# A change to a kernel

A Trainium2 kernel in raw Bass. Each change is traced through the code before it is run; then its result is given, and at the end why.

## The inputs

From the reference program:

~~~python
D_MODEL = 1024
BATCH = 1
SEQ = 256
DEPTH = 2
DEC_BATCH = 8
DEC_SEQ = 1
PAST_LEN = 2048
PAGE_SIZE = 128
D_A = D_MODEL // 2
H_A = 4
DK_A = D_A // H_A
DV_A = D_A // H_A
D_B = D_MODEL // 2
NB_B = 4
BS_B = D_B // NB_B
CONV_W = 4
RG_C = 8.0
H_C = 4
D_C = D_MODEL // 2
DK_C_TOT = D_MODEL // 4
DK_C = DK_C_TOT // H_C
DV_C = D_C // H_C
GATE_RANK = 16
GLA_TAU = 16.0
CHUNK = 64
FFN_DIM = 2816
N_SUB = 3
EPS = 1e-6
IN_SPLITS = (D_A, D_A, D_A, D_A, D_B, D_B, DK_C_TOT, DK_C_TOT, D_C, D_C, GATE_RANK, D_MODEL, D_MODEL, D_MODEL)
N_IN = sum(IN_SPLITS)
kernel_name = 'hybrid_hgrn2_rglru_gla_macaron_adaln_step'
_drawn_inputs = setup_inputs
def setup_inputs(seed: int = 0) -> dict:
    key = jax.random.key(seed)
    ks = iter(jax.random.split(key, 40))
    nrm = lambda shape, s: s * jax.random.normal(next(ks), shape, jnp.float32)
    a0 = jax.random.uniform(next(ks), (DEPTH, D_B), jnp.float32, minval=0.9, maxval=0.999)
    return {
        'x_prompt': nrm((BATCH, SEQ, D_MODEL), 1.0),
        'x_sample': nrm((DEC_BATCH, DEC_SEQ, D_MODEL), 1.0),
        'c_prompt': nrm((BATCH, D_MODEL), 1.0),
        'c_sample': nrm((DEC_BATCH, D_MODEL), 1.0),
        'state_hgrn': nrm((DEPTH, DEC_BATCH, H_A, DK_A, DV_A), 1.0),
        'state_conv': nrm((DEPTH, DEC_BATCH, CONV_W - 1, D_B), 1.0),
        'state_rglru': nrm((DEPTH, DEC_BATCH, D_B), 0.5),
        'state_gla': nrm((DEPTH, DEC_BATCH, H_C, DK_C, DV_C), 1.0),
        'w_ada': nrm((DEPTH, D_MODEL, N_SUB * 3 * D_MODEL), D_MODEL ** -0.5),
        'b_ada': nrm((DEPTH, N_SUB * 3 * D_MODEL), 0.02),
        'norm_gain': 1.0 + nrm((DEPTH, N_SUB, D_MODEL), 0.02),
        'w_ffn_in': nrm((DEPTH, 2, D_MODEL, 2 * FFN_DIM), D_MODEL ** -0.5),
        'w_ffn_out': nrm((DEPTH, 2, FFN_DIM, D_MODEL), FFN_DIM ** -0.5),
        'w_in': nrm((DEPTH, D_MODEL, N_IN), D_MODEL ** -0.5),
        'hgrn_lb_logits': nrm((DEPTH, D_A), 0.1),
        'hgrn_norm': 1.0 + nrm((DEPTH, DV_A), 0.02),
        'conv_w': nrm((DEPTH, CONV_W, D_B), CONV_W ** -0.5),
        'conv_b': nrm((DEPTH, D_B), 0.02),
        'rg_wa': nrm((DEPTH, NB_B, BS_B, BS_B), BS_B ** -0.5),
        'rg_ba': nrm((DEPTH, D_B), 0.02),
        'rg_wx': nrm((DEPTH, NB_B, BS_B, BS_B), BS_B ** -0.5),
        'rg_bx': nrm((DEPTH, D_B), 0.02),
        'rg_lambda': jnp.log(a0) - jnp.log1p(-a0),
        'gla_w_alpha': nrm((DEPTH, GATE_RANK, DK_C_TOT), GATE_RANK ** -0.5),
        'gla_b_alpha': nrm((DEPTH, DK_C_TOT), 0.02),
        'gla_norm': 1.0 + nrm((DEPTH, DV_C), 0.02),
        'w_br_a': nrm((DEPTH, D_A, D_MODEL), D_A ** -0.5),
        'w_br_b': nrm((DEPTH, D_B, D_MODEL), D_B ** -0.5),
        'w_br_c': nrm((DEPTH, D_C, D_MODEL), D_C ** -0.5),
        'w_out': nrm((DEPTH, D_MODEL, D_MODEL), D_MODEL ** -0.5),
        'final_norm': 1.0 + nrm((D_MODEL,), 0.02),
    }
def setup_inputs(seed=0):
    import zlib
    import numpy as np
    out = dict(_drawn_inputs(seed))
    spreads = {}
    factors = {'hgrn_norm': 4.955,
     'conv_b': 2.745,
     'rg_ba': 8.0,
     'rg_bx': 7.784,
     'gla_b_alpha': 4.283,
     'gla_norm': 5.151,
     'final_norm': 2.765}
    for name, (base, spread) in spreads.items():
        noise = np.random.default_rng([zlib.crc32(name.encode()), seed]).standard_normal(out[name].shape)
        drawn = base * np.exp(spread * noise) if base else spread * noise
        out[name] = __import__('jax').numpy.asarray(drawn.astype(out[name].dtype))
    for name, factor in factors.items():
        out[name] = (out[name] * factor).astype(out[name].dtype)
    return out
~~~

## The kernel

This version passes the check below. Parts that the changes do not touch are left out, as marked.

~~~python
import concourse.bass as bass
from concourse import mybir
from contextlib import ExitStack
F = mybir.dt.float32
FR = mybir.dt.float32r
I32 = mybir.dt.int32
ACT = mybir.ActivationFunctionType
ALU = mybir.AluOpType
P = 128
D = 1024
KT = D // P
T, NB = 256, 8
NT = T + NB
# ... lines 14 to 18 left out
SLOTS, RAW, LOOK, UC = 4, 6, 3, 1024
# ... lines 20 to 67 left out
def ring_order():
    out, before = {}, None
    for l, f, b0, places in RING_STAGES:
        start = unit_at(l, f"in{f}", 0)
        for j, at in enumerate(places):
            for i in range(RING):
                if j:
                    after = places[j - 1] + 10 + i * (at - places[j - 1] - 5) // RING
# ... lines 76 to 88 left out
HEAD_AT = {'A': {'sq': 51, 'ms': 52, 'root': 54, 'inverse': 54, 'spread': (55, 56), 'scaled': (56, 58), 'high': 59, 'low': 59}, 'C': {'sq': 57, 'ms': 59, 'root': 62, 'inverse': 62, 'spread': (64, 67), 'scaled': (64, 67), 'high': 67, 'low': 67}}
# ... lines 90 to 163 left out
def trunk(nc, x_prompt, x_sample, c_prompt, c_sample, state_hgrn, state_conv, state_rglru, state_gla,
# ... lines 165 to 168 left out
    with ctx:
        def sem(name):
            return ctx.enter_context(nc.semaphore(name))
        def sb(name, shape, dt=F, c=ctx):
            return c.enter_context(nc.sbuf_tensor(name, shape, dt))
        raw = sb("raw", [P, RAW, UC])
        whi = sb("whi", [P, SLOTS, UC], FR)
        wlo = sb("wlo", [P, SLOTS, UC], FR)
        x = sb("x", [P, KT, NT])
        hH = sb("hH", [P, KT, NT], FR)
# ... lines 179 to 237 left out
        qA, kA = sb("qA", [P, 4, NT], c=c2), sb("kA", [P, 4, NT], c=c2)
        ca = sb("ca", [P, NT], c=c2)
        B, Q, K = {"A": bA, "C": bC}, {"A": qA, "C": qC}, {"A": kA, "C": kC}
        YH = {"a": yH[:, 0:4], "b": yH[:, 4:8], "c": zH[:, 0:4]}
        YL = {"a": yL[:, 0:4], "b": yL[:, 4:8], "c": zL[:, 0:4]}
        flat = lambda t_: t_[:, :, :].rearrange("p k t -> p (k t)")
        O = {"A": Q["A"], "C": V["C"]}
        VT = {"A": VTA, "C": flat(V["A"])[:, 0:D].rearrange("p (t n) -> p t n", t=2)}
        KTT = {"A": flat(K["A"])[:, 0:D].rearrange("p (t n) -> p t n", t=2),
               "C": flat(K["C"])[:, 0:512].rearrange("p (t n) -> p t n", t=2)}
        both_c = X["C"][:, :, :, :].rearrange("p a k t -> p (a k t)")
        stF = {"A": both_c[:, 0:512].rearrange("p (h v) -> p h v", h=H),
               "C": both_c[:, 512:1024].rearrange("p (h v) -> p h v", h=H)}
        vb = X["A"][:, 0].rearrange("p k t -> p (k t)")[:, 0:NB * P]
        DEC = {"A": X["A"][:, 1, :, 0:T], "C": X["C"][:, 1, :, 0:T]}
        crow, hrow = X["A"][0:24, 0, 0:2].rearrange("p k t -> p (k t)"), X["A"][0:NB, 1, 0:2].rearrange("p k t -> p (k t)")
        gate_c = [sg[:, 0], sg[:, 1], X["A"][:, 1, 2], X["A"][:, 1, 3], XB[:, 0], XB[:, 1], XB[:, 2], XB[:, 3]]
        BK = [ctx.enter_context(nc.psum_tensor(f"bank{i}", [P, 512], F)) for i in range(8)]
        AUX = BK[4:]
        vd = nc.dram_tensor("v_rows", [NL, 2, H, NB, P], F).ap()
        landed = [sem(f"landed{i}") for i in range(RAW)]
        ring_in = sem("ring_in")
        first_in = [sem(f"first_in{i}") for i in range(len(FIRST_GROUPS))]
        hi_done = sem("hi_done")
        lo_done = sem("lo_done")
        unit_done = sem("unit_done")
        evac = {"A": sem("evac_act"), "V": sem("evac_dve")}
        PER = {}
        S = {}
        def event(name, per=1):
            S[name], PER[name] = sem(name), per
        for name, per in (
                ("ada_used", 8), ("ada_turned", 1), ("mod_ready", 1), ("sq_ready", 3 * KT), ("ms_done", 3), ("root_done", 3),
                ("xn_ready", 12), ("G_ready", 3), ("h_p", 12), ("h_s", 3), ("h_hi", 12), ("h_lo", 12),
                ("hid_hi", 2 * FT), ("hid_lo", 2 * FT), ("x_ready", 3 * KT),
                ("u_s", 3 * 3), ("u_hi", 3 * (KT + 3)), ("u_lo", 3 * KT), ("shift_hi", 3), ("s_hi", 3), ("s_lo", 3), ("te_s", HY // 2), ("sil_done", HY // 2), ("hid_f", HY // 2),
                ("fb", 8), ("fb_s", 8), ("conv_base", 4),
                ("root_q", 3), ("rec_q", 3), ("spread_q", 3), ("sq_sum", 3),
                ("rowsT", 1), ("rows_evac", 1),
                ("ca_mm", 1), ("ca_done", 1), ("C_alpha", 1), ("C_z", 1), ("A_abs", 1), ("A_ln", 1), ("A_ls", 1), ("A_f", 1), ("A_ek", 1), ("A_k", 1),
                ("C_abs", 1), ("C_ln", 1), ("C_ls", 1), ("C_f", 1),
                ("A_up", 9), ("A_mm", 9), ("A_sc", 9), ("C_up", 9), ("C_mm", 9), ("C_sc", 9),
                ("A_vT", 1), ("A_vTe", 1), ("C_vT", 2), ("C_vTe", 2), ("A_qs", 1), ("C_qs", 1),
                ("rg_u", 1),
                ("conv", 1), ("conv_hi", 1), ("conv_lo", 1), ("rg_mm", 6), ("rg_tanh", 1), ("rg_nt", 1),
                ("rg_sqrt", 1), ("yb", 1), ("yb_hi", 1), ("yb_lo", 1), ("tailT", 1), ("tail_evac", 1),
                ("A_o", 1), ("A_oe", 1), ("C_o", 1), ("C_oe", 1),
                ("A_kT", 1), ("A_kTe", 1), ("C_kT", 1), ("C_kTe", 1),
                ("A_S", 1), ("A_Se", 1), ("C_S", 1), ("C_Se", 1),
                ("v_rows", 2), ("kv", 6), ("st_f", 6), ("st_new", 6), ("so", 6), ("so_T", 6), ("soe", 6),
                ("A_sq", 1), ("A_w", 1), ("A_ms", 1), ("A_root", 1), ("A_rec", 1), ("A_spread", 2), ("A_y", 2), ("A_hi", 1),
                ("A_lo", 1), ("C_sq", 1), ("C_w", 1), ("C_ms", 1), ("C_root", 1), ("C_rec", 1), ("C_spread", 2), ("C_y", 2),
                ("C_hi", 1), ("C_lo", 1),
                ("br_sum", 16), ("g_tanh", 12), ("m_hi", 8), ("m_low", 6), ("m_lo", 2)):
            event(name, per)
        st_in = [sem(f"st_in{i}") for i in range(2)]
        st_out = [sem(f"st_out{i}") for i in range(2)]
        fin_out = sem("fin_out")
# ... lines 296 to 301 stand in the diff
        dve_seq = sem("dve_seq")
        act_seq = sem("act_seq")
        set_load = [sem(f"set_load{i}") for i in range(3)]
        set_pool, set_pe, set_dve, set_act = (sem(n) for n in ("set_pool", "set_pe", "set_dve", "set_act"))
        fin_dve, fin_act, fin_pe, y_out = (sem(n) for n in ("fin_dve", "fin_act", "fin_pe", "y_out"))
        def wait(eng, name, L, i=0):
            eng.wait_ge(S[name], L * PER[name] + i + 1)
        def bc(ap, shape):
            return ap.broadcast_to(shape)
        def unit(L, stage, k):
            return L * UNITS + BASE[stage] + k
        def raw_of(kind, n):
            return LOAD_AT[(kind, n)] % RAW
        def has_landed(eng, kind, n):
            c = LOAD_AT[(kind, n)]
            eng.wait_ge(landed[c % RAW], (c // RAW + 1) * 16)
        def load(sp, kind, n, dst, src):
            c = LOAD_AT[(kind, n)]
            if c >= RAW:
                was, m = LOADS[c - RAW]
                if was == "m":
                    sp.wait_ge(lo_done, m + 1 + SLOTS)
                else:
                    sp.wait_ge(S["ada_used"], m + 1)
            sp.dma_start(dst, src).then_inc(landed[c % RAW], 16)
        def cols_of(n):
            n %= UNITS
            for stage in ("out0", "out1"):
                if BASE[stage] <= n < BASE[stage] + U_OUT:
                    return OUT_K[(n - BASE[stage]) % 3] * P
            if BASE["mix"] <= n < BASE["mix"] + U_MIX:
                return 512 if MIX[n - BASE["mix"]][0] == "rg" else UC
            return UC
        def split_hi(act, n):
            if n >= NL * UNITS:
                return
            s, r, w = n % SLOTS, raw_of("m", n), cols_of(n)
            has_landed(act, "m", n)
            act.wait_ge(unit_done, n + 1)
            nc.scalar.activation(whi[:, s, 0:w], raw[:, r, 0:w], ACT.Copy).then_inc(hi_done, 1)
        def split_lo(dve, n):
            if n >= NL * UNITS:
                return
            s, r, w = n % SLOTS, raw_of("m", n), cols_of(n)
            dve.wait_ge(hi_done, n + 1)
            nc.vector.tensor_tensor(wlo[:, s, 0:w], raw[:, r, 0:w], whi[:, s, 0:w].bitcast(F),
                                    ALU.subtract).then_inc(lo_done, 1)
        def unit_ready(pe, n):
            pe.wait_ge(lo_done, n + 1 + SLOTS)
        def unit_used(eng, n):
            eng.wait_ge(unit_done, n + 1 + SLOTS)
        def group_done(eng, L, stage, g):
            g += G_BASE[(L, stage)]
            e = EV[g]
            eng.wait_ge(evac[e], ev_count(e, g + 1))
        def u_of(L, sub):
            return (L, sub - 1) if sub else (L - 1, 2)
        def early_of(L, f):
# ... lines 360 to 364 left out
        def mm3(out, s, col, rh, rl, start, stop):
            a, b = whi[:, s, col:col + P], wlo[:, s, col:col + P]
# ... lines 367 to 400 left out
        def _(sp):
# ... lines 402 to 424 left out
                s = raw_of("m", n)
                if kind == "in":
                    c = COLS[what] + j * P
                    dst, src = r3(raw[:, s], KT), w_in[L, :, c:c + P]
                elif kind == "rg":
                    w = rg_wa if what == "wa" else rg_wx
                    load(sp, "m", n, r3(raw[:, s, 0:512], 4), w[L].rearrange("n k j -> k n j"))
                    return
                elif kind == "br":
                    w = {"a": w_br_a, "b": w_br_b, "c": w_br_c}[what]
                    dst, src = r3(raw[:, s], 4), w[L, :, j * 256:(j + 1) * 256]
                else:
                    dst, src = r3(raw[:, s], KT), w_out[L, :, j * P:(j + 1) * P]
                load(sp, "m", n, dst, src.rearrange("(k p) n -> p k n", p=P))
            def ring_load(n, before, first_of):
                b, i = n // 8, n % 8
                l, k = ADA_BLOCKS[b]
                if before is None:
                    sp.wait_ge(S["ada_used"], FIRST)
                else:
                    sp.wait_ge(S["ada_used"], 8 * before + i + 1)
                if first_of is not None and first_of != (0, 0):
                    sp.wait_ge(unit_done, SLOTS + unit(first_of[0], f"in{first_of[1]}", 0 if i < 4 else HY))
                sp.dma_start(ring[:, i], w_ada[l, i * P:(i + 1) * P, k * D:(k + 1) * D]).then_inc(ring_in, 16)
            for n in range(13):
                ada_load(n)
            in_load(0, 0, 0)
            for n in range(13, FIRST):
                ada_load(n)
            for kind, n in LOADS[1:]:
                if kind == "a":
                    ada_load(n)
                    continue
                L, k = n // UNITS, n % UNITS
                if k < BASE["out0"]:
                    in_load(L, 0, k)
                elif k < BASE["mix"]:
                    out_load(L, 0, k - BASE["out0"])
                elif k < BASE["in1"]:
                    mix_load(L, k - BASE["mix"])
                elif k < BASE["out1"]:
                    in_load(L, 1, k - BASE["in1"])
                else:
                    out_load(L, 1, k - BASE["out1"])
                for args in RING_LOADS.get(n, ()):
                    ring_load(*args)
            for t in range(2):
                for half in range(2):
                    if half:
                        sp.wait_ge(fin_dve, 3 + t)
                    else:
                        sp.wait_ge(fin_act, KT + 4 + t)
                    sp.dma_start(y_p[0, t * P:(t + 1) * P, half * 512:half * 512 + 512],
                                 stage[:, t, half * 512:half * 512 + 512]).then_inc(y_out, 16)
            sp.wait_ge(fin_act, KT + 6)
            sp.wait_ge(fin_dve, 5)
            sp.dma_start(y_s[:, 0, :], xc[0:NB, 0, :]).then_inc(y_out, 16)
# ... lines 482 to 488 stand in the diff
                    mm(bank[:, c:c + T], ones[:, 0:P], ones[:, :], start=True, stop=True)
            pe.wait_ge(set_load[2], 48)
            for k in range(KT):
                last = tr(AUX[2][:, k * 9:k * 9 + 9], xc[0:9, 1, k * P:(k + 1) * P], ident[0:9, 0:9])
            last.then_inc(set_pe, 1)
            pe.wait_ge(set_load[1], 32)
            for t in range(2):
                for k in range(KT):
                    last = tr(BK[2 * t + k // 4][:, (k % 4) * P:(k % 4 + 1) * P],
                              stage[:, t, k * P:(k + 1) * P], ident[:, :])
            last.then_inc(set_pe, 1)
            for k in range(KT):
                last = tr(AUX[3][:, k * 8:k * 8 + 8], xc[0:8, 0, k * P:(k + 1) * P], ident[0:8, 0:8])
            last.then_inc(set_pe, 1)
            pe.wait_ge(set_dve, 1)
            def ada_units(n0, count):
                for n in range(n0, n0 + count):
                    b, kt = n // 8, n % 8
                    ps = ada_bank(b)
                    if kt == 0 and ADA_BEFORE[b] is not None:
                        wait(pe, "ada_turned", 0, ADA_BEFORE[b])
                    if n < FIRST:
                        pe.wait_ge(first_in[FIRST_OF[n]], 16 * len(FIRST_GROUPS[FIRST_OF[n]]))
                        tile = first[:, n, :]
                    elif b in RING_OF:
                        if kt == 0:
                            pe.wait_ge(ring_in, 16 * RING * (RING_OF[b] + 1))
                        tile = ring[:, kt, :]
                    else:
                        has_landed(pe, "a", n)
                        tile = raw[:, raw_of("a", n), :]
                    src = tile.rearrange("p (b j i) -> p j b i", j=4, i=32)
                    for j in range(4):
                        last = mm(ps[32 * j:32 * j + 32, 0:256].rearrange("p (b i) -> p b i", i=32),
                                  cst[:, kt], src[:, j], start=(kt == 0), stop=(kt == KT - 1))
                    last.then_inc(S["ada_used"], 1)
            def ada_group(L, stage, k):
                if (L, stage, k) in ADA_FIRST:
                    ada_units(*ADA_FIRST[(L, stage, k)])
            def add_squares(k):
                wait(pe, "sq_ready", 0, k)
                for j in range(4):
                    last = mm(AUX[3][32 * j:32 * j + 32, 0:NT // 4], ones[:, 0:32],
                              tmp[:, k, NT // 4 * j:NT // 4 * (j + 1)], start=(k == 0), stop=(k == KT - 1))
                if k == KT - 1:
                    last.then_inc(S["ms_done"], 1)
            def square_sums(L, sub):
                b = sub + 2 if sub == 0 else sub - 1
                wait(pe, "sq_sum", L if sub else L - 1, b)
                for k in (0,) + tuple(range(SUMMED[b], KT)):
                    if k:
                        wait(pe, "sq_ready", L, sub * KT + k)
                    last = mm(AUX[3][:, 0:NT], ones[:, 0:P], tmp[:, k], start=(k == 0), stop=(k == KT - 1))
                last.then_inc(S["ms_done"], 1)
            def final_sums():
                wait(pe, "sq_sum", NL - 1, 2)
                mm(AUX[3][:, 0:NT], ones[:, 0:P], tmp[:, 0], start=True, stop=False)
                wait(pe, "sq_ready", NL, KT - 2)
                mm(AUX[3][:, 0:NT], ones[:, 0:P], tmp[:, KT - 2], start=False, stop=True).then_inc(S["ms_done"], 1)
            def spread_root(L, sub):
                wait(pe, "rec_q", L, sub)
                for j in range(4):
                    last = mm(AUX[3][:, 128 + NT // 4 * j:128 + NT // 4 * (j + 1)], bc(ident[:, 32 * j:32 * j + 1], [P, P]),
                              rq[:, :], start=True, stop=True)
                last.then_inc(S["spread_q"], 1)
# ... lines 554 to 559 stand in the diff
                if f == 1:
                    wait(pe, "tail_evac", L)
                    wait(pe, "ada_turned", 0, ADA_BLOCKS.index((L, 7)))
                for k in range(U_IN):
                    n = unit(L, si, k)
                    unit_ready(pe, n)
                    b = (k + 3 * f) % 4
                    if k >= 4:
                        group_done(pe, L, si, k - 4)
                    elif f == 1 and b < 3:
                        group_done(pe, L, "mix", last_on_bank(b))
                    elif f == 0 and L:
                        group_done(pe, L - 1, "out1", 4 + (b + 1) % 4)
                    for kt in range(KT):
                        if k < first:
                            if k == 0:
                                ul, ub = u_of(L, 2 * f)
                                wait(pe, "u_lo", ul, ub * KT + U_LAST[kt])
                            if k < EM:
                                last = mm3(BK[b][:, 0:UW], n % SLOTS, kt * P, uH[:, kt], uL[:, kt], kt == 0, kt == KT - 1)
                            else:
                                if k == EM and kt == 0:
                                    wait(pe, "s_lo", L, 2 * f)
                                last = mm3(BK[b][:, 0:EW], n % SLOTS, kt * P, eH[:, kt, 0:EW], eL[:, kt, 0:EW],
                                           kt == 0, kt == KT - 1)
                            if k == 0 and kt == 5:
                                square_sums(L, 2 * f)
                            continue
                        if (L, f, k) == (0, 0, 0):
                            pe.wait_ge(set_dve, 2 + KT + 1 + kt + 1)
                        elif k == first and kt % 2 == 0:
                            wait(pe, "h_lo", L, f * 8 + kt // 2)
                        last = mm3(BK[b][:, 0:NT], n % SLOTS, kt * P, hH[:, kt], hL[:, kt], kt == 0, kt == KT - 1)
                    last.then_inc(unit_done, 1)
                    ada_group(L, si, k)
                for k in range(U_OUT):
                    n = unit(L, so, k)
                    t, part = k // 3, k % 3
                    unit_ready(pe, n)
                    if k < 3:
                        wait(pe, "hid_lo", L, f * FT + (7, 15, FT - 1)[k])
                    if part == 0:
                        group_done(pe, L, *((so, t - 4) if t >= 4 else (si, U_IN - 4 + t)))
                    for i in range(OUT_K[part]):
                        kt = part * 8 + i
                        last = mm3(in_bank(f, t)[:, 0:NT], n % SLOTS, i * P, hidH[:, kt], hidL[:, kt],
                                   kt == 0, kt == FT - 1)
                    last.then_inc(unit_done, 1)
                    if part == 1 and t in (4, 7) and (L, f) == (NL - 1, 1):
                        for i in range(t - 4 if t == 4 else 4, min(t, KT - 1)):
                            final_T(i)
                        if t == 7:
                            final_sums()
                    ada_group(L, so, k)
            def final_T(k):
                pe.wait_ge(fin_act, k + 1)
                for t in range(2):
                    bank = AUX[k // 4] if t == 0 else (AUX[2], BK[3])[k // 4]
# ... lines 618 to 621 left out
            def ca_sums(L):
                pe.wait_ge(alpha_in, (L + 1) * 80)
                for j in range(4):
                    for kt in (2 * j, 2 * j + 1):
                        last = mm(AUX[3][32 * j:32 * j + 32, 0:NT], wca[:, kt, :], tmp[:, kt], start=(kt % 2 == 0),
                                  stop=(kt % 2 == 1))
                last.then_inc(S["ca_mm"], 1)
            def alpha(L):
                wait(pe, "ca_done", L)
                pe.wait_ge(set_pool, 4)
                for jj in range(2):
                    last = mm(AUX[2][:, jj * 256:jj * 256 + 256], wal[:, jj * P:(jj + 1) * P],
                              ca[:, 0:256], start=True, stop=True)
                for jj in range(2):
                    last = mm(AUX[3][:, jj * 8:jj * 8 + 8], wal[:, jj * P:(jj + 1) * P],
                              ca[:, 256:264], start=True, stop=True)
                last.then_inc(S["C_alpha"], 1)
            def level(L, br, li):
# ... lines 640 to 651 left out
                for tile in range(2):
                    if m == 128 and tile == 1:
                        continue
                    for h in range(H):
# ... lines 656 to 665 left out
                        if m < 32:
                            w = 16 if m else 32
                            for c in range(4):
# ... lines 669 to 673 left out
                                last = mm(out, k_[:, r_], q_c, start=True, stop=True)
                            continue
                        if m < 128:
                            for c in range(0, P, 2 * m):
                                last = mm(AUX[bank][c:c + m, col:col + m], K[br][rows_, j, s0 + c:s0 + c + m],
                                          Q[br][rows_, j, s0 + c + m:s0 + c + 2 * m], start=True, stop=True)
                            continue
                        last = mm(AUX[bank][:, col:col + n], k_, q_, start=True, stop=True)
# ... lines 682 to 686 left out
            def outputs(L, br):
# ... lines 688 to 694 left out
                for h in range(H):
                    o = AUX[base + h // 2][:, (h % 2) * T:(h % 2 + 1) * T]
                    v0, v1 = (VT[br][:, t, h * P:(h + 1) * P] for t in range(2))
                    mm(o, v0, sc[br][:, h, 0:T], start=True, stop=False)
                    last = mm(o[:, P:T], v1, sc[br][:, h, T:T + P], start=False, stop=True)
# ... lines 700 to 708 left out
            def final_state(L, br):
# ... lines 710 to 712 left out
                for h in range(H):
                    for t in range(2):
                        last = mm(AUX[base][0:dk, h * P:(h + 1) * P], KTT[br][:, t, h * dk:(h + 1) * dk],
                                  VT[br][:, t, h * P:(h + 1) * P], start=(t == 0), stop=(t == 1))
                last.then_inc(S[br + "_S"], 1)
            def sample_o(L, i, bank):
# ... lines 719 to 731 left out
                for e in range(1 if br == "A" else 2):
                    rows_ = slice(0, P) if br == "A" else slice(64 * e, 64 * e + 64)
                    q_ = qs[rows_, j if br == "A" else 4 + j]
                    for n in range(4):
                        last = mm((AUX[1], bank)[e][32 * n:32 * n + 32, 0:256].rearrange("p (b v) -> p b v", b=NB), q_,
                                  st[rows_, i % 2, :, 32 * n:32 * n + 32], start=True, stop=True)
                last.then_inc(S["so"], 1)
            def head_ms(L, br):
                wait(pe, br + "_sq", L)
                base = 0 if br == "A" else 2
                for h in range(H):
                    last = mm(AUX[base][32 * h:32 * h + 32, 0:NT], ones[:, 0:32], X["A"][:, 0, h], start=True, stop=True)
                last.then_inc(S[br + "_ms"], 1)
            def head_spread(L, br, pair):
# ... lines 746 to 751 left out
                for e in range(2):
                    r_ = 32 * (2 * pair + e)
                    last = mm(AUX[base + e][:, 0:NT], bc(ident[r_:r_ + 32, r_:r_ + 1], [32, P]),
                              X["A"][r_:r_ + 32, 1, 0], start=True, stop=True)
                last.then_inc(S[br + "_spread"], 1)
            def mixer(L):
# ... lines 758 to 765 left out
                for u, (kind, what, j) in enumerate(MIX):
                    n = unit(L, "mix", u)
                    s = n % SLOTS
                    unit_ready(pe, n)
                    if kind == "in":
                        ps = take_bank()
                        for k in range(KT):
# ... lines 773 to 786 left out
                            last = mm3(ps[:, 0:NT], s, k * P, hH[:, k], hL[:, k], k == 0, k == KT - 1)
# ... lines 788 to 799 left out
                    elif j == 0:
                        two = [take_bank()[:, 0:NT]]
                        for i, ks_ in ((0, range(6)), (1, range(6)), (0, (6, 7))):
# ... lines 803 to 805 left out
                            for k in ks_:
# ... lines 807 to 810 left out
                                last = mm3(two[i], (n + i) % SLOTS, k * P, yH[:, k], yL[:, k], k == 0, k == KT - 1)
# ... lines 812 to 815 left out
                    last.then_inc(unit_done, 1)
# ... lines 817 to 819 left out
                        for j in range(4):
                            tr(AUX[0][:, j * 32:j * 32 + 24], crow[:, j * P:(j + 1) * P], ident[0:24, 0:24])
                            last = tr(AUX[0][:, j * 32 + 24:j * 32 + 32], hrow[:, j * P:(j + 1) * P], ident[0:8, 0:8])
                        last.then_inc(S["rowsT"], 1)
                        group_done(pe, L, "out0", KT - 1)
                    if u == AT["ca"]:
                        ca_sums(L)
                    if u == AT["alpha"]:
                        alpha(L)
                    if u == AT["A_vT"]:
                        wait(pe, "rows_evac", L)
                        evacuated(pe, L, "i", 3)
                        values_T(L, "A", 0, 0)
                        values_T(L, "A", 1, 1).then_inc(S["A_vT"], 1)
                    for t in range(2):
                        if u == AT["C_vT"][t]:
                            if t == 0:
                                evacuated(pe, L, "cv", 3)
                                wait(pe, "soe", L, 1)
                            else:
                                wait(pe, "C_vTe", L, 0)
                            values_T(L, "C", t, 1).then_inc(S["C_vT"], 1)
                    for br in "AC":
                        for li in range(9):
                            if u == PE_LV[br][li]:
                                level(L, br, li)
                    for i in range(6):
                        if u == AT["so"][i]:
                            sample_o(L, i, take_bank() if i >= 4 else None)
                    for br in "AC":
                        if u == AT[br + "_out"]:
                            outputs(L, br)
                        if u == HEAD_AT[br]["ms"]:
                            head_ms(L, br)
                        for pair in range(2):
                            if u == HEAD_AT[br]["spread"][pair]:
                                head_spread(L, br, pair)
                        if u == AT[br + "_kT"]:
                            kend_T(L, br)
                        if u == AT[br + "_S"]:
                            final_state(L, br)
                    if u == AT["tailT"]:
                        wait(pe, "A_Se", L)
                        wait(pe, "C_Se", L)
                        for jj in range(4):
                            last = tr(AUX[0][0:20, jj * P:(jj + 1) * P], tail[:, jj], ident[:, :])
                        last.then_inc(S["tailT"], 1)
                    ada_group(L, "mix", u)
            ada_units(0, 6)
            pe.wait_ge(set_pool, 3)
            for k in range(KT):
                add_squares(k)
            pe.wait_ge(set_load[0], 16 * N_ROWS)
            for j in range(NL):
                tr(AUX[2][:, 80 + j * 76:80 + (j + 1) * 76], rows[0:76, j, :], ident[0:76, 0:76])
            for j in range(NL):
                last = tr(AUX[2][:, 240 + j * 72:240 + (j + 1) * 72], rows[0:72, 2 + j, :], ident[0:72, 0:72])
# ... lines 877 to 884 stand in the diff
                mixer(L)
                ffn(L, 1)
            group_done(pe, NL - 1, "out1", 6)
            for k in range(KT - 1):
                final_samples(k)
            group_done(pe, NL - 1, "out1", KT - 1)
            wait(pe, "sq_ready", NL, KT - 1)
            pe.wait_ge(fin_act, KT)
            for out, c in ((BK[2][:, 0:1], slice(0, P)), (BK[2][:, 1:2], slice(P, T)), (BK[2][0:NB, 2:3], slice(T, NT))):
                mm(out, rstd[:, 0, c], ident[:, 0:1], start=True, stop=False)
                last = mm(out, tmp[:, KT - 1, c], ones[:, 0:1], start=False, stop=True)
            last.then_inc(fin_pe, 1)
            pe.wait_ge(fin_act, KT + 1)
            final_T(KT - 1)
            final_samples(KT - 1).then_inc(fin_pe, 1)
        @block.gpsimd
        def _(pool):
            g = nc.gpsimd
            g.memset(ident[:, :], 0.0).then_inc(set_pool, 1)
            pool.wait_ge(set_pool, 1)
            g.affine_select(out=ident[:, :], in_=ident[:, :], compare_op=ALU.not_equal, fill=1.0, base=0,
                            pattern=[[-1, P]], channel_multiplier=1).then_inc(set_pool, 1)
            g.memset(cst[:, :, :], 0.0)
# ... lines 908 to 913 stand in the diff
            g.iota(mask[:, 1, :].bitcast(I32), pattern=[[0, P]], base=0, channel_multiplier=1)\
             .then_inc(set_pool, 1)
            pool.wait_ge(set_pool, 3)
            g.memset(qs[:, :, :], 0.0)
            g.memset(wal[:, :], 0.0).then_inc(set_pool, 1)
            n_mask = [1]
            def pm_(ins):
                ins.then_inc(set_mask, 1)
                n_mask[0] += 1
                pool.wait_ge(set_mask, n_mask[0])
            pool.wait_ge(set_mask, 1)
            pm_(g.tensor_tensor(mask[:, 0, :], mask[:, 4, :], mask[:, 3, :], ALU.mult))
            for k in range(7, 0, -1):
                pm_(g.tensor_single_scalar(mask[:, k, :], mask[:, 0, :], float(2 ** (k - 1)), ALU.is_ge))
            for k in range(1, 7):
                pm_(g.tensor_tensor(mask[:, k, :], mask[:, k, :], mask[:, k + 1, :], ALU.subtract))
            pm_(g.tensor_copy(mask[:, 0, :], ident[:, :]))
            def st_load(L, i):
                br, j = BATCHES[i]
                if i >= 2:
                    wait(pool, "so", L, i - 2)
                    pool.wait_ge(st_out[i % 2], L * 48 + (i // 2) * 16)
                if br == "A":
                    src = state_hgrn[L:L + 1, :, j].rearrange("o b d v -> d (o b) v")
                    g.dma_start(st[:, i % 2], src).then_inc(st_in[i % 2], 16)
                else:
                    src = state_gla[L:L + 1, :, 2 * j:2 * j + 2].rearrange("o b e d v -> e d (o b) v")
                    for e in range(2):
                        g.dma_start(st[64 * e:64 * e + 64, i % 2], src[e]).then_inc(st_in[i % 2], 16)
            def st_store(L, i):
                br, j = BATCHES[i]
                wait(pool, "st_new", L, i)
                if br == "A":
                    dst = hg_s[L:L + 1, :, j].rearrange("o b d v -> d (o b) v")
                else:
                    dst = gl_s[L:L + 1, :, 2 * j:2 * j + 2].rearrange("o b e d v -> (e d) (o b) v")
                g.dma_start(dst, st[:, i % 2]).then_inc(st_out[i % 2], 16)
            def rows_out(L, n):
                wait(pool, "v_rows", L, n)
                for q in range(4):
                    g.dma_start(vd[L, n, :, :, 32 * q:32 * q + 32].rearrange("h b i -> b h i"),
                                vr["AC"[n]][32 * q + 24:32 * q + 32, :].rearrange("b (h i) -> b h i", h=H)).then_inc(vd_out, 16)
            def outer(L, i):
                br, j = BATCHES[i]
                if i == 0:
                    wait(pool, "A_k", L)
                else:
                    wait(pool, "st_new", L, i - 1)
                pool.wait_ge(vd_out, L * 128 + (64 if br == "A" else 128))
                parts = [(slice(0, P), j)] if br == "A" else [(slice(64 * e, 64 * e + 64), 2 * j + e) for e in range(2)]
                for rows_, h in parts:
                    n = rows_.stop - rows_.start
                    g.dma_start(vb[rows_], vd[L, "AC".index(br), h:h + 1].rearrange("o b v -> o (b v)").broadcast_to([n, NB * P])).then_inc(vb_in, 16)
            def mixer(L):
                lx = slice(L, L + 1)
                if L:
                    wait(pool, "ca_mm", L - 1)
                    wait(pool, "C_alpha", L - 1)
# ... lines 972 to 1006 left out
                for n in range(6):
                    wait(pool, "m_hi", L, n)
                    g.tensor_tensor(yL[:, n], tmp[:, n], yH[:, n].bitcast(F), ALU.subtract).then_inc(S["m_low"], 1)
# ... lines 1010 to 1022 left out
        def _(act):
# ... lines 1024 to 1030 left out
            for l in range(NL):
                for row, src in row_src[l]:
                    act.dma_start(rows[row:row + src.shape[0], l, :], src).then_inc(set_load[0], 16)
# ... lines 1034 to 1075 left out
            def high(L, sub, p_):
# ... lines 1077 to 1079 left out
                a(hH[:, 2 * p_:2 * p_ + 2], tmp[:, 2 * p_:2 * p_ + 2], ACT.Copy).then_inc(S["h_hi"], 1)
# ... lines 1081 to 1198 left out
            def mixer(L):
# ... lines 1200 to 1209 left out
                for u, (kind, what, j) in enumerate(MIX):
# ... lines 1211 to 1268 left out
                    for br, w_ in (("A", 512), ("C", 256)):
                        if u == AT[br + "_kT"] + 1:
                            wait(act, br + "_kT", L)
                            for t in range(2):
                                last = a(KTT[br][:, t], AUX[(0 if br == "A" else 2) + t][:, 0:w_], ACT.Copy)
# ... lines 1274 to 1347 left out
                    for br in "AC":
                        at = HEAD_AT[br]
                        if u == at["sq"]:
# ... lines 1351 to 1358 left out
                        if u == at["root"]:
# ... lines 1360 to 1366 left out
                        if u == at["high"]:
# ... lines 1368 to 1391 left out
            for k in range(KT):
                if k == 0:
                    act.wait_ge(set_dve, dve_tiles + KT)
                a(hH[:, k, 0:T], tmp[:, k, 0:T], ACT.Identity, bias=mod[:, k, 0:1]).then_inc(set_act, 1)
                if k == 0:
                    act.wait_ge(set_dve, dve_tiles + KT + 1)
                    a(hH[:, :, T:NT], tmp[:, :, T:NT], ACT.Copy).then_inc(set_act, 1)
            split_hi(act, 2)
            act.sem_inc(S["h_hi"], 4)
            act.sem_inc(S["h_p"], 4)
# ... lines 1402 to 1416 left out
        def _(dve):
# ... lines 1418 to 1422 left out
            dve.sem_inc(lo_done, SLOTS)
# ... lines 1424 to 1435 left out
            dve.sem_inc(set_dve, 1)
# ... lines 1437 to 1443 left out
            dve.sem_inc(S["x_ready"], KT)
# ... lines 1445 to 1448 left out
            def small_start():
# ... lines 1450 to 1454 left out
                dve.sem_inc(set_dve, 1)
            def small_end():
# ... lines 1457 to 1474 left out
                dve.sem_inc(set_mask, 1)
# ... lines 1476 to 1531 left out
            def low(L, sub, p_):
                k = slice(2 * p_, 2 * p_ + 2)
                wait(dve, "h_hi", L, sub * 4 + p_)
                tt(hL[:, k], tmp[:, k], hH[:, k].bitcast(F), ALU.subtract).then_inc(S["h_lo"], 1)
            def shift_low(L, b):
                sub = (b + 1) % 3
                wait(dve, "shift_hi", L, b)
                for c, n in ((NB, 2), (10 + UW - 1, 1), (10 + NT, 9)):
                    tt(eL[:, :, c:c + n], mod[:, sub * 24:sub * 24 + 8, 0:n], eH[:, :, c:c + n].bitcast(F), ALU.subtract)
# ... lines 1541 to 1546 left out
            def u_low(L, b, t):
# ... lines 1548 to 1550 left out
                v.scalar_tensor_tensor(uL[:, t, 0:T], x[:, t, 0:T], Gs[:, t, 0:1], uH[:, t, 0:T].bitcast(F),
                                       ALU.mult, ALU.subtract)
                if t in U_END:
# ... lines 1554 to 1557 left out
                    tt(uL[:, g, T:NT], us[:, g], uH[:, g, T:NT].bitcast(F), ALU.subtract)\
                        .then_inc(S["u_lo"], len(U_GROUPS[i]))
            def samples_low(L, sub):
                wait(dve, "s_hi", L, sub)
                tt(eL[:, :, 0:NB], tmp[:, :, T:NT], eH[:, :, 0:NB].bitcast(F), ALU.subtract).then_inc(S["s_lo"], 1)
# ... lines 1563 to 1572 left out
            def add_tile(L, ps, t):
# ... lines 1574 to 1579 left out
                dve.sem_inc(S["x_ready"], 1)
            def ffn(L, f):
# ... lines 1582 to 1586 left out
                def low_hidden(pair):
                    wait(dve, "hid_hi", L, pair + f * FT)
                    tt(hidL[:, pair], hid[:, pair % 2, 0:NT], hidH[:, pair].bitcast(F), ALU.subtract)\
                        .then_inc(S["hid_lo"], 1)
                for k in range(U_IN):
# ... lines 1592 to 1596 left out
                    if k < first:
# ... lines 1598 to 1605 left out
                        if k % 2 == 0:
                            dve.sem_inc(S["te_s"], 1)
# ... lines 1608 to 1655 left out
            def mixer(L):
# ... lines 1657 to 1679 left out
                def update(br, li):
# ... lines 1681 to 1692 left out
                    shape = [P, n_h, T // (2 * m), m]
                    qv, kv = halves(q_, m), halves(k_, m)
                    if li < 9:
                        tt(qv[:, :, :, 1], qv[:, :, :, 1], bc(d[:, :, :, 0], shape), ALU.mult)
                    last = tt(kv[:, :, :, 0], kv[:, :, :, 0], bc(d[:, :, :, 1], shape), ALU.mult)
# ... lines 1698 to 1750 left out
                for u, (kind, what, j) in enumerate(MIX):
# ... lines 1752 to 1811 left out
                    if u > 0 and MIX[u - 1][:2] == ("br", "c"):
                        for n in range(2 * MIX[u - 1][2], 2 * MIX[u - 1][2] + 2):
# ... lines 1814 to 1816 left out
                            tt(yL[:, n], tmp[:, n], yH[:, n].bitcast(F), ALU.subtract).then_inc(S["m_lo"], 1)
# ... lines 1818 to 1891 left out
                    if u == EARLY_AT["conv"][3]:
# ... lines 1893 to 1895 left out
                        dve.sem_inc(S["conv"], 1)
                    if u == EARLY_AT["conv_lo"]:
                        wait(dve, "conv_hi", L)
                        tt(zL[:, :], cv, zH[:, :].bitcast(F), ALU.subtract).then_inc(S["conv_lo"], 1)
# ... lines 1900 to 1943 left out
                    if u == RG_AT["low"]:
                        wait(dve, "yb_hi", L)
                        tt(yL[:, 4:8], bg, yH[:, 4:8].bitcast(F), ALU.subtract).then_inc(S["yb_lo"], 1)
                        own(L)
                    for br in "AC":
                        at = HEAD_AT[br]
                        base = 0 if br == "A" else 2
                        r_ = X["A"][:, 1, 0]
                        if u == at["sq"] + 1:
# ... lines 1953 to 1957 left out
                        if u == at["inverse"]:
                            wait(dve, br + "_root", L)
                            v.reciprocal(r_, r_).then_inc(S[br + "_rec"], 1)
                        for pair in range(2):
                            if u == at["scaled"][pair]:
# ... lines 1963 to 1968 left out
                        if u == at["low"]:
                            wait(dve, br + "_hi", L)
                            tt(YL[br.lower()], O[br][:, :, :], YH[br.lower()].bitcast(F), ALU.subtract)\
# ... lines 1972 to 1983 left out
            dve.sem_inc(set_dve, 1)
# ... lines 1985 to 2000 left out
            for k in range(KT):
                dve.wait_ge(set_act, 1 + k + (k > 0))
                last = v.scalar_tensor_tensor(hL[:, k, 0:T], tmp[:, k, 0:T], mod[:, k, 0:1], hH[:, k, 0:T].bitcast(F),
                                             ALU.add, ALU.subtract)
                if k == 0:
                    dve.wait_ge(set_act, 2)
                    last = tt(hL[:, :, T:NT], tmp[:, :, T:NT], hH[:, :, T:NT].bitcast(F), ALU.subtract)
# ... lines 2008 to 2010 left out
            for name in ("xn_ready", "h_lo"):
                dve.sem_inc(S[name], 4)
            for name in ("h_s", "s_hi", "s_lo"):
                dve.sem_inc(S[name], 1)
# ... lines 2015 to 2033 left out
def kernel(**inputs):
# ... lines 2035 to 2039 left out
    for name in _INS:
        a = _np.ascontiguousarray(inputs[name])
        arrays[f"in_{name}"] = a
        args.append(nc.dram_tensor(f"in_{name}", a.shape, mybir.dt.from_np(a.dtype), kind="ExternalInput").ap())
    for i, shape in enumerate(_OUTS):
        args.append(nc.dram_tensor(f"out_{i}", shape, F, kind="ExternalOutput").ap())
# ... lines 2046 to 2048 left out
~~~

## The check

Each version is built for the chip and then run in the instruction-level simulator with its race detector on. The run must end, and the outputs must be finite and agree with the reference within bounds. A version can fail by a data race, a semaphore race, a deadlock, NaN or inf, wrong values, a read of memory that it has not written, or a refusal by the build. The simulator fills memory that was never written with NaN and refuses most reads of bytes that still belong to an earlier tile.

## Change 1, to the kernel above

~~~diff
--- before.py
+++ after.py
@@ -296,6 +296,7 @@
         stored = sem("stored")
         direct = sem("direct")
         vd_out, vb_in = sem("vd_out"), sem("vb_in")
+        set_fill = sem("set_fill")
         rows_in = sem("rows_in")
         set_mask = sem("set_mask")
         alpha_in = sem("alpha_in")
@@ -482,7 +483,6 @@
         @block.tensor
         def _(pe):
             mm, tr = nc.tensor.matmul, nc.tensor.transpose
-            pe.sem_inc(unit_done, SLOTS)
             pe.wait_ge(set_pool, 3)
             for bank in AUX:
                 for c in range(0, 512, T):
@@ -554,6 +554,39 @@
             def keep_warm(n):
                 for _ in range(n):
                     mm(AUX[2][:, 0:T], ones[:, 0:P], ones[:, :], start=True, stop=True)
+            def scratch_rows():
+                fw, fm = whi[:, :, :].rearrange("p s c -> p (s c)"), hH[:, :, :].rearrange("p k t -> p (k t)")
+                def spaced(flat_, at, n, every, c):
+                    return flat_[:, at:at + n * every].rearrange("p (n e c) -> p n e c", e=every, c=c)[:, :, 0]
+                def w_plain(i):
+                    return fw[:, i * P:(i + 1) * P]
+                def w_same(i):
+                    return fw[:, i * P:i * P + 1].broadcast_to([P, P])
+                def w_step(step, at=0):
+                    if step == 32:
+                        return lambda i: fw[:, at + 4 * i:at + 4 * i + P * step:step]
+                    return lambda i: fw[:, at + 4 * (i % 2):at + 4 * (i % 2) + P * step:step]
+                m_plain = lambda o, n=T: fm[:, o:o + n]
+                m_same = fm[:, 0:2].rearrange("p (o c) -> p o c", o=1).broadcast_to([P, P, 2])
+                m_spaced = lambda every, c, at=0: spaced(fm, at, T, every, c)
+                forms = [(w_plain, m_plain(o)) for o in (0, 4, 8, 12, 16, 32, 64)]
+                forms += [(w_step(e), m_plain(0)) for e in (2, 4, 8, 16, 24)]
+                forms += [(w_step(8, 1), m_plain(0)), (w_step(8, 2), m_plain(0))]
+                forms += [(w_plain, m_spaced(e, 4)) for e in (2, 4, 8)]
+                forms += [(w_plain, m_spaced(2, 8)), (w_plain, m_spaced(2, 16))]
+                forms += [(w_step(8), m_spaced(2, 4)), (w_step(8), m_spaced(2, 4, 4))]
+                forms += [(w_same, m_plain(0)), (w_same, m_plain(0, 512)), (w_same, m_plain(0, NT)), (w_plain, m_same)]
+                pe.wait_ge(set_fill, 1)
+                for w_, m_ in forms:
+                    n = 1
+                    for d in m_.shape[1:]:
+                        n *= d
+                    out = AUX[2][:, 0:n]
+                    if len(m_.shape) == 3:
+                        out = out.rearrange("p (n c) -> p n c", c=m_.shape[2])
+                    for i in range(8):
+                        last = mm(out, w_(i), m_, start=True, stop=True)
+                last.then_inc(unit_done, SLOTS)
             def ffn(L, f):
                 si, so = f"in{f}", f"out{f}"
                 first = early(L, f)
@@ -877,8 +910,10 @@
             last.then_inc(set_pe, 1)
             ada_units(6, 2)
             spread_root(0, 0)
-            ada_units(8, 8)
+            ada_units(8, 5)
             pe.wait_ge(set_dve, 2)
+            scratch_rows()
+            ada_units(13, 3)
             keep_warm(WARM)
             for L in range(NL):
                 ffn(L, 0)
@@ -908,6 +943,8 @@
             g.memset(ones[:, :], 1.0)
             g.memset(epst[:, :], EPS)
             g.memset(rstd[:, :, NT:UW], 1.0)
+            g.memset(hH[:, :, :].bitcast(F), 0.5)
+            g.memset(whi[:, :, :].bitcast(F), 0.5).then_inc(set_fill, 1)
             for br in "AC":
                 g.memset(sc[br][:, :, :], 0.0)
             g.iota(mask[:, 0, :].bitcast(I32), pattern=[[1, P]], base=0, channel_multiplier=0)
~~~

### Trace

1. The hunks, in order.
 - Hunk 1 adds one semaphore, `set_fill`.
 - Hunk 2 removes `pe.sem_inc(unit_done, SLOTS)` from the head of the PE queue.
 - Hunk 3 adds `scratch_rows`. It reads `whi` through `fw` and `hH` through `fm`, writes `AUX[2]`, waits on `set_fill`, and ends with `last.then_inc(unit_done, SLOTS)`.
 - Hunk 4 cuts `ada_units(8, 8)` into 8–12 and 13–15, with `pe.wait_ge(set_dve, 2)` and `scratch_rows()` between them.
 - Hunk 5 adds two Pool memsets of 0.5, over `hH` and `whi`. The second increments `set_fill`.

2. Bounds of the stationary views.
 - `whi` is `[P, 4, 1024]`, so `fw` has 4096 columns.
 - `w_plain(i)` takes i = 0, 3, 7 to columns 0:128, 384:512 and 896:1024.
 - `w_step(e)` alternates starts 0 and 4. For e = 24 the slice ends at 4 + 3072 = 3076.
 - With `at` = 2 and step 8 the end is 6 + 1024 = 1030.
 - Would the step-32 branch overrun? For i = 7 it would end at 28 + 4096 = 4124, past 4096. The list is `(2, 4, 8, 16, 24)`, so that branch is never called.
 - `w_same(i)` takes one column repeated 128 times. `spread_root` already gives a stationary operand of that kind with `bc(ident[...], [P, P])`, though not visibly in float32r.

3. Bounds of the moving views.
 - `fm` has 8 × 264 = 2112 columns.
 - `m_plain(64)` ends at 320, and the longest plain form is 0:512.
 - `m_spaced(8, 4)` slices 0:2048 and yields `[P, 64, 4]`, which is 256 columns.
 - `m_spaced(2, 16)` slices 512 columns into `[P, 16, 16]`, and `m_spaced(2, 4, 4)` ends at 516.
 - `m_same` is `[P, 128, 2]`, again 256 columns.
 - The output is `AUX[2][:, 0:n]` with n of 256, 264 or 512, and it is rearranged with the same c when the view has three dimensions.
 - The largest output is 512 fp32, which is exactly one bank. The Trainium skill's PSUM page gives that as the limit of one matmul. All 128 partitions are used, and dim 0 stays the partition.

4. Are the operand kinds legal? `whi` and `hH` are both `FR`, the pair `mm3` already multiplies, and the engine is PE writing PSUM. The steps are in elements, and each start is a multiple of 4 bytes, including `at` = 1. One point stays less certain. The fill is written as `F` through `bitcast(F)`, while the visible producers of float32r operands write them as `FR`. The value 0.5 is a power of two, so no rounding can change it. The Trainium skill states no rule that a float32r operand must come from an `FR` write, nor that one need not, so a refusal stays possible but unshown.

5. Who fills the bytes before the first read? Pool writes `hH`, then `whi`, and only `whi` carries the increment. Does `set_fill` = 1 also cover `hH`? The GPSIMD page says consecutive Pool instructions are no barrier between cores, but a core starts instruction N+1 only after finishing its share of N. Completion of `whi` needs all eight cores, and each has by then done its own 16 partitions of `hH`. Its writes are counted as landed at completion. `pe.wait_ge(set_fill, 1)` therefore covers both buffers, and all 2112 and 4096 columns of them. The fill itself waits on nothing beyond `set_pool` 1, which Pool raises for itself, so `set_fill` always arrives. `set_pool` 3 comes later than before, but it still comes.

6. Can `scratch_rows` destroy something in `AUX[2]`?
 - The transposes of c sit at 0:72 and those of `rows` at 80:232 and 240:384.
 - `keep_warm` overwrote 0:256 after the same `pe.wait_ge(set_dve, 2)`. The new writes go to 512, so columns 256:384 are the new ground.
 - The reader ahead of the increment that raises `set_dve` to 2 is in left-out lines of the opening DVE work. The columns 240:256 of the last transpose group were already overwritten at this point, and that group is one 72-column block per layer. A reader finishing only part of it before the increment is unlikely, but the lines are not printed.
 - A read of the same bank after `set_dve` 2 would already have met `keep_warm`, if `WARM` is above zero.

7. Does the cut break the accumulation of block 1? Units 8–15 all belong to b = 1: `start` is at unit 8 and `stop` at unit 15. The scratch matmuls come between 12 and 13 with `start=True`, which clears the bits of a whole bank. If `ada_bank(1)` were `AUX[2]`, the partial sum would be lost. Units 8–15 formerly ran before `pe.wait_ge(set_dve, 2)`, while the `rows` transposes in `AUX[2]` could still be unread. Writing 0:256 of that bank then would have ruined them. So block 1 lies in another bank, and its bits survive.

8. Values of `unit_done`. Before, it was 4 from the start. Now it goes from 0 to 4 at the last scratch matmul. The form list has 7 + 5 + 2 + 3 + 2 + 2 + 4 = 25 entries, so there are 200 matmuls. The first unit makes it 5. `split_hi` for n = 0 to 3 waits for 1 to 4, and n = 4 waits for 5, as before. `unit_used` and `ring_load` add `SLOTS`, so their thresholds still hold. Does an increment of 4 on an engine instruction fit? `u_low` has `.then_inc(S["u_lo"], len(U_GROUPS[i]))`, a listed-length increment on DVE, so the builder accepts a count there. All increments are on PE, and PE matmuls finish in program order, so there is no second source to confuse a wait.

9. Are the new reads ordered with the real writers? `split_hi` writes `whi` only after `act.wait_ge(unit_done, n + 1)`. For n = 0 that is the last scratch matmul, which follows `set_fill`. Both the Pool write and the PE reads are thus ordered before it. The first `hH` writer is ACT: `a(hH[:, k, 0:T], ...)` after `act.wait_ge(set_dve, dve_tiles + KT)`. The printed `split_hi(act, 2)` follows that loop, and unit 2 comes third in the ring, so splits 0 and 1 belong before it on the in-order ACT queue. Those calls are left out. If they stand there, their wait orders `hH` as well.

10. Can the delayed `unit_done` make a cycle? PE reaches the scratch after `spread_root(0, 0)`, which waits on `rec_q`, and after `set_dve` 2. The cycle would need ACT to sit in `split_hi(0)` before taking the first root, or DVE to sit in `split_lo(0)` before it raises `set_dve` to 2. Visible lines put `split_hi(act, 2)` at the very end of the opening ACT work, after the first `hH`. The positions of splits 0 and 1 are left out. PE itself needs nothing of theirs before the scratch. Units 13–15 come after it, but `in_load(0, 0, 0)` and the ada loads wait for no `unit_done`. No printed line closes a cycle.

11. What becomes of the filler afterwards? ACT writes `hH[:, k, 0:T]` for eight k and `hH[:, :, T:NT]`, so all of it is replaced. Each split writes exactly the `cols_of(n)` columns that its unit reads. The scratch output in `AUX[2]` is followed by `keep_warm`, and later users start their groups anew. No 0.5 reaches an output.

12. Weighing. Bounds, bank size, fill order and the accumulation of block 1 all close. The riskiest new access is the PE read of `whi` and `hH`, closed by `pe.wait_ge(set_fill, 1)` in front and `act.wait_ge(unit_done, n + 1)` behind. What remains rests on left-out lines: first a possible refusal over the float32r fill or forms, then a cycle through an early `split_hi(0)`, then a race on `hH`. None is shown, so the forecast is a pass.

Verdict before the run: it passes the check (chance of passing: 69 in 100).

### Result

The version passed the check. It also gave the right result on a Trainium2 chip.

## Why change 1 passed

A near version failed with a data race:

~~~text
RaceCondition: Single-core race (core 0)
WRITE(whi) without proper synchronization with prior op READ(whi) which is PE instruction #325, but this WRITE is only synchronized with PE instructions through #112.
Prior Instruction I-1581 :  PE Matmult out=[dt.float32@bank6_set:[[512, 128], [1, 256]]] in=[dt.float32r@hH_set:[[2112, 128], [0, 128], [1, 2]], dt.float32r@whi_set:[[4096, 128], [1, 128]]] start_tensor_calc=True stop_tensor_calc=True tile_size=(128, 128) tile_position=(0, 0) 
[cut]
~~~

From that version to this one:

~~~diff
--- before.py
+++ after.py
@@ -586,5 +586,6 @@
                         out = out.rearrange("p (n c) -> p n c", c=m_.shape[2])
                     for i in range(8):
-                        mm(out, w_(i), m_, start=True, stop=True)
+                        last = mm(out, w_(i), m_, start=True, stop=True)
+                last.then_inc(unit_done, SLOTS)
             def ffn(L, f):
                 si, so = f"in{f}", f"out{f}"
@@ -913,5 +914,4 @@
             pe.wait_ge(set_dve, 2)
             scratch_rows()
-            pe.sem_inc(unit_done, SLOTS)
             ada_units(13, 3)
             keep_warm(WARM)
~~~

The easiest place to break is the first overwrite of `whi`. `scratch_rows` reads `whi` and `hH` on PE, and ACT later overwrites `whi` in `split_hi`, held against those reads only by `act.wait_ge(unit_done, n + 1)`. In this version the opening `SLOTS` credits ride on the last scratch matmul: `last.then_inc(unit_done, SLOTS)`. The PSUM page's rule decides it: an increment attached to the engine instruction fires on its completion, while a sequencer-only instruction waits only for dispatch of what precedes it. The tensor-engine page adds that matmuls complete in program order, so one increment on the last covers all 200.

The near version put the same credits on a standalone `pe.sem_inc(unit_done, SLOTS)` after `scratch_rows()`. Its message has a write to `whi` synchronized only through PE instruction #112, while the read is #325. That read has moving pattern `[0, 128], [1, 2]` and stationary step 1 over 128, which is the form `(w_plain, m_same)`, the last in `forms`. The writer is not named; likely it is `split_hi`. The `[cut]` hides the rest. On the read side, `pe.wait_ge(set_fill, 1)` orders the fill before the matmuls.

The trace in hindsight. The forecast was right. Steps 8 and 9 decided it: the credits sit on the last scratch matmul, PE matmuls finish in order, and `split_hi` waits for them. They did not set this against a sequencer increment, the one difference that matters. The 25 forms, 200 matmuls and column bounds recount. The pass settles, for the build and the simulator, step 4's doubt over the `F` fill and step 10's over a cycle; the chip run gave the right result too. Steps 6, 9 and 10 rested partly on left-out lines: the reader ahead of `set_dve` 2, the places of splits 0 and 1, and the bodies of `in_load` and `ada_load`.

To carry over. When PE work that reads a buffer is put ahead of a credit that lets another engine overwrite it, check that the increment is attached to the last reading matmul or a later one, and not to a separate sequencer instruction such as `pe.sem_inc` with no covering wait or drain before it, which signals dispatch only.
